# A change to a kernel

A Trainium2 kernel in raw Bass. Each change is traced through the code before it is run; then its result is given, and at the end why.

## The inputs

From the reference program:

~~~python
D_MODEL = 1024
BATCH = 1
SEQ = 512
DEPTH = 2
DEC_BATCH = 8
DEC_SEQ = 16
PAST_LEN = 512
CHUNK = 64
N_EVEN = (DEPTH + 1) // 2
N_ODD = DEPTH // 2
HEAD_DIM = 64
MIX_WIDTH = D_MODEL
FOX_WIDTH = MIX_WIDTH // 2
FOX_HEADS = FOX_WIDTH // HEAD_DIM
RW_WIDTH = MIX_WIDTH - FOX_WIDTH
RW_HEADS = RW_WIDTH // HEAD_DIM
W_LORA = 64
A_LORA = 64
G_LORA = 128
FOX_COLS = 3 * FOX_WIDTH + FOX_HEADS
RW_OFF_W = 3 * RW_WIDTH
RW_OFF_A = RW_OFF_W + W_LORA
RW_OFF_G = RW_OFF_A + A_LORA
RW_COLS = RW_OFF_G + G_LORA
EVEN_IN = FOX_COLS + RW_COLS
Q_BLOCK = 128
GM_CHUNK = 128
GM_GROUPS = 8
GM_WIDTH = D_MODEL
GM_GDIM = GM_WIDTH // GM_GROUPS
D_FF = 2816
FFN_RES_SCALE = 0.5
RMS_EPS = 1e-6
LN_EPS = 1e-5
GN_EPS = 64e-5
kernel_name = 'fox_rwkv7_gmlp_streaming_step'
~~~

The reference program's inputs, by name, type and shape:

~~~text
x_prompt: float32 [1, 512, 1024]
x_sample: float32 [8, 16, 1024]
cache_fox_k: float32 [1, 8, 512, 8, 64]
cache_fox_v: float32 [1, 8, 512, 8, 64]
cache_fox_logf: float32 [1, 8, 512, 8]
state_rwkv: float32 [1, 8, 8, 64, 64]
state_rwkv_shift: float32 [1, 8, 1, 1792]
norm_g: float32 [2, 6, 1024]
ffn_w_in: float32 [2, 2, 1024, 5632]
ffn_w_out: float32 [2, 2, 2816, 1024]
even_w_in: float32 [1, 1024, 3336]
fox_bf: float32 [1, 8]
rw_mu: float32 [1, 1792]
rw_w0: float32 [1, 512]
rw_w2: float32 [1, 64, 512]
rw_a0: float32 [1, 512]
rw_a2: float32 [1, 64, 512]
rw_g2: float32 [1, 128, 512]
rw_kk: float32 [1, 512]
rw_ka: float32 [1, 512]
rw_rk: float32 [1, 8, 64]
rw_ln_g: float32 [1, 512]
rw_ln_b: float32 [1, 512]
even_w_out: float32 [1, 1024, 1024]
gm_w_in: float32 [1, 1024, 2048]
gm_ln_g: float32 [1, 1024]
gm_ln_b: float32 [1, 1024]
gm_w_s: float32 [1, 8, 128, 128]
gm_b_s: float32 [1, 8, 128]
gm_w_out: float32 [1, 1024, 1024]
~~~

## The kernel

This version passes the check below. Parts that the changes do not touch are left out, as marked.

~~~python
import math
from contextlib import ExitStack
import concourse.bass as bass
from concourse import mybir
F32 = mybir.dt.float32
F32R = mybir.dt.float32r
ALU = mybir.AluOpType
ACT = mybir.ActivationFunctionType
AX = mybir.AxisListType.X
P = 128
D = 1024
KD = D // P
# ... lines 13 to 15 left out
TOK = TT * P
HALF = TOK // 2
# ... lines 18 to 36 left out
ATT = {"tri_ones": 512, "tri_streams": P, "causal": P}
def columns(table):
    at, out = 0, {}
    for name, n in table.items():
        out[name] = slice(at, at + n)
# ... lines 42 to 58 left out
RW_ACT = {
    "first": """
        tanh_w+ tanh_g+ kk_sq+ sig_w+ sig_a+ ts0 ts1 p+ p_inv+ gate+ ts2 ts3 log+ inverse+
    """.split(),
    "prompt": """
        tanh_w+ tanh_g+ t_first hi-- b_tok k_tok v_tok a_tok y1a2 y1b2 sig_w+ G y1a3 y1b3 sig_a+
        kk_sq+ gate+ y1a4 y1b4 y_sq- p+ p_inv+ y1a5 y1b5 log+ y_log- y1a6 y1b6 y_inverse- inverse+ W
# ... lines 66 to 115 left out
def build(nc, io):
    ctx = ExitStack()
    with ctx:
        def sb(name, shape, dt=F32):
            return ctx.enter_context(nc.sbuf_tensor(name, shape, dt))
        def sem(name):
            return ctx.enter_context(nc.semaphore(name))
        x = sb("x", [P, TT, D])
        y = sb("y", [P, TT, D])
        act_hi = sb("act_hi", [P, KD, TOK], F32R)
        act_lo = sb("act_lo", [P, KD, TOK], F32R)
        with ExitStack() as gated_stage:
            u_bias = gated_stage.enter_context(nc.sbuf_tensor("u_bias", [P, KD, TOK], F32))
        pair_raw = [sb(f"pair_raw{i}", [P, KD, P]) for i in range(2)]
# ... lines 130 to 146 left out
        ident = sb("ident", [P, P])
# ... lines 148 to 158 left out
        with ExitStack() as even:
            def eb(name, shape, dt=F32):
                return even.enter_context(nc.sbuf_tensor(name, shape, dt))
# ... lines 162 to 165 left out
            with ExitStack() as fox:
                def fb(name, shape, dt=F32):
                    return fox.enter_context(nc.sbuf_tensor(name, shape, dt))
# ... lines 169 to 172 left out
                esum, rsum = fb("esum", [P, 8]), fb("rsum", [P, 8])
# ... lines 174 to 185 left out
            with ExitStack() as wkv:
                def wb(name, shape, dt=F32):
                    return wkv.enter_context(nc.sbuf_tensor(name, shape, dt))
# ... lines 189 to 201 left out
        with ExitStack() as odd:
            def ob(name, shape):
                return odd.enter_context(nc.sbuf_tensor(name, shape, F32))
            u_cols = ob("u_cols", [P, KD, TOK])
            ws, ws_t = ob("ws", [P, KD, P]), ob("ws_t", [P, KD, P])
            ws_new, ws_new_t = ob("ws_new", [P, KD, P]), ob("ws_new_t", [P, KD, P])
            ln_g, ln_b = ob("ln_g", [P, D]), ob("ln_b", [P, D])
            bs, bs_new = ob("bs", [1, KD, P]), ob("bs_new", [1, KD, P])
            ln_stat = ob("ln_stat", [P, 7, TT])
            gain_cols = ob("gain_cols", [P, KD])
        gated = [xn[i].rearrange("p (g t) -> p g t", t=P) for i in range(2)]
        f_rows, c8 = xn_buf[0:FOXH, 0:TOK], xn_buf[0:FOXH, D:D + SEQ]
        c8_memory = nc.dram_tensor("forget_sums", [1, FOXH * SEQ], F32, kind="Internal").ap()
        att = {n: att_const[:, ATT_AT[n]] for n in ATT}
        tri_ones, tri_streams, causal = (att[n] for n in ("tri_ones", "tri_streams", "causal"))
        yflat = y[:, :, :].rearrange("p t d -> p (t d)")
        ktok = yflat[:, 0:TT * FOXW].rearrange("p (t c) -> p t c", c=FOXW)
        last_rows = yflat[0:9, 2560:2560 + 14 * P]
        prev = [norm_buf[:, D * i:D * i + 1 + TOK] for i in range(2)]
# ... lines 221 to 227 stand in the diff
        kt_cache = [pair_raw[i][:, :, :].rearrange("p (a k) c -> p a (k c)", a=2) for i in range(2)]
        prob2, prob_t2 = xn_buf[:, 0:TOK], xn_buf[:, TOK:2 * TOK]
        c_all, out2 = xn_buf[0:NSEQ * FOXH, 2 * TOK:3 * TOK], xn_buf[:, 3 * TOK:3 * TOK + P]
        rwc = {n: rw_const[:, RWC_AT[n]] for n in RWC if "reset" not in n}
        two_heads, eye, stream_rows = (rwc[n] for n in ("two_heads", "eye", "stream_rows"))
        def level_mask(lv):
            return rwc["levels"][:, (lv - 1) * HEAD:lv * HEAD]
        rows_raw = f_all[:, :, :].rearrange("p a b -> p (a b)")
        par_rows, shift_rows = rows_raw[0:42, 0:P], rows_raw[0:NSEQ * 14, P:2 * P]
        mu_shift, mu_rest = c8_buf[:, 0:14 * NSEQ].rearrange("p (i s) -> p i s", s=NSEQ), c8_buf[:, P:P + 14]
        t0, t5, t1, t3, t6, t7, t8 = (yflat[:, 512 * i:512 * i + 512] for i in range(7))
        t2_prompt = yflat[:, 3584:4104].rearrange("p (n c) -> p n c", c=1 + HEAD)
        t2_streams = yflat[:, 4104:4648].rearrange("p (n c) -> p n c", c=1 + NEW)
        prompt_state = state[1]
        gB_even, gK = (norm_buf[:, D * i:D * i + D].rearrange("p (h c) -> p h c", h=8) for i in range(2))
        gB = [gB_even, gB_odd]
        q_inv, t_inv, y1, lt_even = (norm_buf[:, 512 * i:512 * i + 512] for i in range(4, 8))
        lt_m = [lt_even, lt_odd]
        b_tok, k_tok, v_tok, a_tok = (xn_buf[:, 512 * i:512 * i + 512] for i in range(4))
        raw0, raw1 = (pair_raw[i][:, :, :].rearrange("p k c -> p (k c)") for i in range(2))
# ... lines 248 to 253 left out
        ps = ctx.enter_context(nc.psum_tensor("ps", [P, 8, 512], F32))
# ... lines 255 to 267 left out
        s_out = sem("outputs_summed")
        s_evict = sem("outputs_read")
        s_gpost = sem("g_post_loaded")
        s_gpre = sem("g_pre_loaded")
        s_sq = [sem("post_squares"), sem("pre_squares")]
        s_rt = [sem("post_root"), sem("pre_root")]
        s_rc = [sem("post_reciprocal"), sem("pre_reciprocal")]
        s_yg = [sem("y_times_gain_low"), sem("y_times_gain_high")]
        s_bias = sem("root_bias")
        s_xnew = sem("x_updated")
        s_xn = sem("xn_written")
        s_tr = sem("xn_transposed")
        s_ahi = sem("act_hi_written")
        s_alo = sem("act_lo_written")
        s_store, s_rsp = sem("y_stored"), sem("prompt_state_stored")
        s_f_raw, s_f_hi, s_f_split, s_f_mm = (sem(n) for n in ("f_raw_loaded", "f_hi_written", "f_split", "f_products"))
        s_att_const, s_z, s_fa, s_logf = (sem(n) for n in ("att_const_loaded", "f_logits", "f_functions", "logf_done"))
# ... lines 285 to 292 stand in the diff
        s_rwd, s_rwa, s_rwe, s_rwp = (sem(f"rw_{n}_steps") for n in ("dve", "act", "pe", "pool"))
        s_gm, s_ws0, s_wt, s_wt_read = (sem(n) for n in (
            "spatial_loaded", "ws_new_cleared", "spatial_turned", "spatial_read"))
        s_mean, s_vsq, s_vroot, s_vinv, s_offset, s_v, s_v_gain, s_v_new, s_new_v = (sem(n) for n in (
            "v_mean", "v_squares", "v_root", "v_inverse", "v_offset", "v_normalised", "new_v_times_gain", "new_v_done",
            "new_v_stored"))
        s_early, s_ub, s_ug, s_gu = (sem(n) for n in ("early_rows_loaded", "u_times_bias", "u_times_gain", "gain_part"))
        s_spatial, s_gated, s_ghi, s_glo = (sem(n) for n in ("spatial_products", "gated", "gated_hi", "gated_lo"))
        s_f_read, s_fall, s_call, s_callr = (sem(n) for n in (
            "f_rows_copied", "f_all_loaded", "c_all_summed", "c_all_read"))
        s_sel0, s_sel, s_qb0, s_qkn = (sem(n) for n in ("sel_all_cleared", "sel_all_set", "q_blocks_cleared", "qk_new_set"))
        s_kc = [sem(f"k_cache{i}_loaded") for i in range(2)]
        s_vc = [sem(f"v_cache{i}_loaded") for i in range(2)]
        s_tk, s_kta, s_ktd = (sem(n) for n in ("cache_turned", "kt01_read", "kt23_read"))
        s_sc2, s_mn2, s_ex2, s_rs2, s_pt2, s_ptr2 = (sem(n + "2") for n in (
            "scores", "minimum", "exponentials", "row_sum_inverse", "prob_turned", "prob_t_read"))
        s_o2, s_on2, s_ot2, s_oh2, s_ol2 = (sem(n + "2") for n in (
            "products", "products_scaled", "products_turned", "fox_hi", "fox_lo"))
        block = ctx.enter_context(nc.Block())
# ... lines 312 to 317 left out
        def sp_pair(sp, n, src_of):
            for c in range(2):
                sp.wait_ge(s_pair_lo[c], n + 1)
                sp.dma_start(pair_raw[c][:, :, :], src_of(c)).then_inc(s_pair_raw[c], 16)
# ... lines 322 to 335 left out
        def act_split_pair(act, c, n):
            act.wait_ge(s_pair_raw[c], (n + 1) * 16)
            act.wait_ge(s_pair_mm[c], n + 1)
            act.activation(pair_hi[c][:, :, :], pair_raw[c][:, :, :], ACT.Copy).then_inc(s_pair_hi[c], 1)
        def dve_split_pair(dve, c, n):
            dve.wait_ge(s_pair_hi[c], n + 1)
            dve.tensor_tensor(pair_lo[c][:, :, :], pair_raw[c][:, :, :], pair_hi[c][:, :, :].bitcast(F32),
                              ALU.subtract).then_inc(s_pair_lo[c], 1)
# ... lines 344 to 358 left out
        def dve_split_row(dve, i, base):
# ... lines 360 to 364 left out
            dve.tensor_tensor(row_lo[i % n][:, :], raw, row_hi[i % n][:, :].bitcast(F32),
                              ALU.subtract).then_inc(s_row_lo, 1)
        def pe_pair(pe, n):
            for c in range(2):
                pe.wait_ge(s_pair_lo[c], n + 2)
                pe.wait_ge(s_pair_read[c], n + 1)
                for k in range(KD):
                    for w, a in ((pair_hi, act_hi), (pair_hi, act_lo), (pair_lo, act_hi)):
                        for h in range(2):
                            mm = pe.matmul(ps[:, 2 * c + h, 0:HALF], w[c][:, k, :],
                                           a[:, k, h * HALF:(h + 1) * HALF],
                                           start=(k == 0 and w is pair_hi and a is act_hi),
# ... lines 377 to 383 left out
        def pe_first_pair(pe, n, m=None):
            for h in range(2):
                at = HALF if m is None else P * tiles_first(m)
                cols = slice(at, TOK) if h else slice(0, at)
                if m is not None:
                    pe.wait_ge(s_alo, 5 * m + (TT if h else tiles_first(m)))
                for c in range(2):
# ... lines 391 to 393 left out
                    for k in range(KD):
# ... lines 395 to 398 left out
                        for w, a in ((pair_hi, act_hi), (pair_hi, act_lo), (pair_lo, act_hi)):
                            mm = pe.matmul(ps[:, 2 * c + h, 0:cols.stop - cols.start], w[c][:, k, :], a[:, k, cols],
                                           start=(k == 0 and w is pair_hi and a is act_hi),
# ... lines 402 to 536 left out
        def dve_ffn(dve, f):
            for c in range(FF_CHUNKS):
                n0, r0, h0, g0 = ffn_counts(f"ffn{f}", c)
                hb = hid_base(f, c)
                def tile(j, last, m=None):
# ... lines 542 to 553 left out
                    dve.tensor_tensor(halves(hid_lo, j), hid[:, :, :], halves(hid_hi, j).bitcast(F32),
                                      ALU.subtract).then_inc(s_hid_lo, 1)
# ... lines 556 to 569 left out
                def evict(g, t):
# ... lines 571 to 575 left out
                    else:
                        dve.wait_ge(s_evict, g0 * TT + 1)
                        dve.tensor_tensor(dst, dst, ps[:, bank, :], ALU.add).then_inc(s_evict, 1)
# ... lines 579 to 604 left out
        def act_turned(act, m, t):
            act.wait_ge(s_tr, 5 * m + t + 1)
            b = TURN_BANKS[t]
            act.activation(act_hi[:, :, t * P:(t + 1) * P],
# ... lines 609 to 655 left out
        def dve_turned(dve, m, t):
            dve.wait_ge(s_ahi, 5 * m + t + 1)
            b = TURN_BANKS[t]
            cols = slice(t * P, (t + 1) * P)
            dve.tensor_tensor(act_lo[:, :, cols],
                              ps[:, b:b + 2, :].rearrange("p a (k c) -> p (a k) c", c=P),
                              act_hi[:, :, cols].bitcast(F32), ALU.subtract).then_inc(s_alo, 1)
# ... lines 663 to 675 left out
        def dve_norm(dve, m, scale, evict):
            dve.wait_ge(s_sq[0], 10 * (m - 1) + TT)
            dve.tensor_scalar(stat[:, 7, :], stat[:, 0, :], 1 / D / scale ** 2, RMS_EPS / scale ** 2,
                              ALU.mult, ALU.add).then_inc(s_bias, 1)
            dve.wait_ge(s_gpost, 16 * m)
            for s in range(TT):
# ... lines 682 to 695 left out
                dve.scalar_tensor_tensor(out=x[:, s, :], in0=y[:, s, :], scalar=stat[:, 2, s:s + 1],
                                         in1=x[:, s, :], op0=ALU.mult, op1=ALU.add).then_inc(s_xnew, 1)
# ... lines 698 to 708 left out
        def pe_turn(pe, m, t):
# ... lines 710 to 714 left out
            for k in range(KD):
                mm = pe.transpose(ps[:, b + k // 4, k % 4 * P:(k % 4 + 1) * P],
                                  xn[t % 2][:, k * P:(k + 1) * P], ident[:, :])
            mm.then_inc(s_tr, 1)
        def sp_norm_gains(sp, m):
            layer, i = divmod(m, 3)
            if m:
# ... lines 722 to 725 left out
                sp.dma_start(g_post[:, :], io["norm_g"][pl, 2 * pi + 1:2 * pi + 2, :].broadcast_to([P, D]))\
                  .then_inc(s_gpost, 16)
            if m < NORMS:
                if m:
                    sp.wait_ge(s_xn, 5 * m)
                sp.dma_start(g_pre[:, :], io["norm_g"][layer, 2 * i:2 * i + 1, :].broadcast_to([P, D]))\
# ... lines 732 to 735 left out
        def sp_even_in(sp):
# ... lines 737 to 739 left out
            sp.dma_start(bf_all[:, :], io["fox_bf"].broadcast_to([P, FOXH])).then_inc(s_f_raw, 16)
# ... lines 741 to 749 left out
            sp.dma_start(att_const[:, :], io["att_const"]).then_inc(s_att_const, 16)
# ... lines 751 to 758 left out
            for k in range(KD):
# ... lines 760 to 764 left out
                if 2 <= k < 6:
                    pair = slice(2 * SEQ * (k - 2), 2 * SEQ * (k - 1))
                    sp.dma_start(norm_buf[:, pair], c8_memory[:, pair].broadcast_to([P, 2 * SEQ])).then_inc(s_cr, 16)
        def pe_even_in(pe):
# ... lines 769 to 771 left out
            pe.transpose(ps[:, 5, 0:42], par_rows[:, :], ident[0:42, 0:42])
            pe.transpose(ps[:, 5, 128:240], shift_rows[:, :], ident[0:112, 0:112]).then_inc(s_par, 1)
            pe.wait_ge(s_f_split, 1)
            for h in range(2):
                cols = slice(h * HALF, (h + 1) * HALF)
                for k in range(KD):
                    for w, a in ((f_hi, act_hi), (f_hi, act_lo), (f_lo, act_hi)):
                        mm = pe.matmul(ps[0:FOXH, 6 + h, 0:HALF], w[:, k, :], a[:, k, cols],
                                       start=(k == 0 and w is f_hi and a is act_hi),
# ... lines 781 to 785 left out
            for t in range(TT):
                mm = pe.transpose(ps[:, 4, t * FOXH:(t + 1) * FOXH], f_rows[:, t * P:(t + 1) * P],
                                  ident[0:FOXH, 0:FOXH])
# ... lines 789 to 791 left out
            def turn_keys(t):
                if t >= 2:
                    pe.wait_ge(s_kt_read, t - 1)
                for p in range(4):
                    mm = pe.transpose(ps[:, 6 + t % 2, p * P:(p + 1) * P], qk[:, 4 + p, t * P:(t + 1) * P], ident[:, :])
# ... lines 797 to 799 left out
            pe.wait_ge(s_att_const, 16)
# ... lines 801 to 812 left out
            def turn_last(columns):
                for i in columns:
                    mm = pe.transpose(ps[0:9, 1 + i // 4 % 3, i % 4 * P:(i % 4 + 1) * P], last_cols[:, i, :], ident[:, :])
# ... lines 816 to 826 left out
            pe_rows(pe, KD, 1, r0, g0, act_hi, act_lo, beside_rows, pairs_read=n0 + NQK + NRW + 1)
# ... lines 828 to 884 left out
        def dve_even_in(dve):
            n0, r0, g0 = (before("even_in", i) for i in range(3))
            dve.wait_ge(s_f_hi, 1)
            dve.tensor_tensor(f_lo[:, :, :], f_raw[:, :, :], f_hi[:, :, :].bitcast(F32), ALU.subtract)\
# ... lines 889 to 910 left out
            dve.tensor_tensor(logf[:, :, :], ps[:, 4, 0:TT * FOXH].rearrange("p (t h) -> p t h", h=FOXH),
                              bf_all[:, :].rearrange("p (o h) -> p o h", o=1).broadcast_to([P, TT, FOXH]),
                              ALU.add).then_inc(s_z, 1)
# ... lines 914 to 917 left out
            dve.tensor_scalar(mu_rest, par[:, 0:14], -1.0, 1.0, ALU.mult, ALU.add)
            dve.tensor_tensor(mu_shift, ps[:, 5, 128:240].rearrange("p (s i) -> p i s", s=NSEQ),
                              par[:, 0:14].rearrange("p (i o) -> p i o", o=1).broadcast_to([P, 14, NSEQ]),
# ... lines 921 to 924 left out
            dve.scalar_tensor_tensor(out=logf[:, :, :], in0=logf[:, :, :], scalar=0.0, in1=f_tmp[:, :, :],
                                     op0=ALU.min, op1=ALU.subtract).then_inc(s_logf, 1)
# ... lines 927 to 929 left out
            for j in range(NRW):
# ... lines 931 to 941 left out
                for c in range(2):
# ... lines 943 to 947 left out
                    dve.scalar_tensor_tensor(out=halves(rw, i), in0=wide(2 * c), scalar=mu_rest[:, i:i + 1],
                                             in1=prev[c][:, 0:TOK].rearrange("p (a b) -> p a b", a=2),
                                             op0=ALU.mult, op1=ALU.add).then_inc(s_pair_read[c], 1)
# ... lines 951 to 963 left out
                    dve.tensor_copy(last_rows[:, 12 * P:14 * P], ps[0:9, 1, 0:2 * P]).then_inc(s_kt_read, 1)
            for t in (0, 2, 4):
                wait_output(dve, 0, t, KD, r0, g0)
                dve.tensor_copy(vtok[:, t, :], ps[:, EVEN_BANKS[t], :]).then_inc(s_evict, 1)
        def sp_even_outputs(sp):
            sp.wait_ge(s_evict, (before("even_in", 2) + 1) * TT + 1)
            store(sp, io["fv_p"][0, 0].rearrange("(t p) h d -> p t (h d)", p=P), vtok[:, 0:4, :])
            store(sp, io["fv_s"][0].rearrange("s t h d -> (s t) (h d)"), vtok[:, 4, :])
            sp.wait_ge(s_kt_read, TT)
            store(sp, io["fk_p"][0, 0].rearrange("(t p) h d -> p t (h d)", p=P), ktok[:, 0:4, :])
            store(sp, io["fk_s"][0].rearrange("s t h d -> (s t) (h d)"), ktok[:, 4, :])
            sp.wait_ge(s_kt_read, TT + 2)
            store(sp, io["rsh_p"][0, 0], last_rows[0:1, :])
            store(sp, io["rsh_s"][0].rearrange("s o c -> (s o) c"), last_rows[1:9, :])
            sp.wait_ge(s_logf, 1)
            store(sp, io["fl_p"][0, 0].rearrange("(t p) h -> p t h", p=P), logf[:, 0:4, :])
            store(sp, io["fl_s"][0].rearrange("s t h -> (s t) h"), logf[:, 4, :])
# ... lines 981 to 1017 stand in the diff
                        dve.wait_ge(s_pt, 2 * (n - 1))
                    dve.tensor_tensor_reduce(out=prob[n % 2][h][:, 0:kl], in0=ps[:, b + h, 0:kl],
# ... lines 1020 to 1053 stand in the diff
                if n >= 2:
                    pe.wait_ge(s_bs, 2 * n - 2)
# ... lines 1056 to 1074 stand in the diff
                pe.wait_ge(s_pta, n + 1)
                pe.wait_ge(s_ptd, n + 1)
                if n >= 2:
                    pe.wait_ge(s_ol, n - 1)
                for k in range(qt + 1):
                    for h in range(2):
                        mm = pe.matmul(ps[64 * h:64 * h + 64, 6 + n % 2, 0:P],
                                       vtok[:, k, p * P + 64 * h:p * P + 64 * h + 64],
                                       prob_t[h][:, k * P:(k + 1) * P], start=(k == 0), stop=(k == qt))
                mm.then_inc(s_o, 1)
# ... lines 1085 to 1093 stand in the diff
                    turn(n)
        flat = ps[:, :, :].rearrange("p b c -> p (b c)")
        def sp_streams(sp):
            sp.wait_ge(s_par, 1)
            for b in range(NSEQ):
                sp.dma_start(f_all[:, :, FOXH * b:FOXH * b + FOXH],
                             io["cache_fox_logf"][0, b].rearrange("(t p) h -> p t h", p=P)).then_inc(s_fall, 16)
            sp.wait_ge(s_store, sum(stores))
            sp.dma_start(new_mask, io["new_mask"].rearrange("p (b c) -> p b c", c=P)).then_inc(s_att_const, 16)
            for b in range(NSEQ):
                slot = b % 2
                if b == 1:
                    sp.wait_ge(s_ol, PSTEPS)
                if b == 2:
                    sp_rwkv_loads(sp)
                if b >= 2:
                    sp.wait_ge(s_tk, 2 * (b - 1))
                sp.dma_start(k_cache[slot], io["cache_fox_k"][0, b].rearrange("(t p) h d -> p t (h d)", p=P))\
# ... lines 1112 to 1116 left out
        def pe_streams(pe):
            def keys(b):
# ... lines 1119 to 1122 left out
                for p in range(4):
# ... lines 1124 to 1127 left out
                    for k in range(4):
                        mm = pe.transpose(ps[:, p, k * P:(k + 1) * P], k_cache[b % 2][:, k, p * P:(p + 1) * P],
                                          ident[:, :])
                    if p % 2:
                        mm.then_inc(s_tk, 1)
            def forgets():
                pe.wait_ge(s_fall, 16 * NSEQ)
                rows = slice(0, NSEQ * FOXH)
# ... lines 1136 to 1142 left out
            def scores(b):
                pe.wait_ge(s_kta, b + 1)
                pe.wait_ge(s_ktd, b + 1)
                for p in range(4):
                    pe.matmul(ps[32 * p:32 * p + 32, 4, :], q_blocks[:, b, p, :], kt_cache[p // 2][:, p % 2, :],
                              start=True, stop=False, skip_group_check=True)
                for p in range(4):
                    pe.matmul(ps[32 * p:32 * p + 32, 5, 0:P], q_blocks[:, b, p, :], k_new[:, p, :],
                              start=True, stop=False, skip_group_check=True)
                pe.matmul(ps[:, 4, :], sel_all[:, b, :], c_all[:, 0:SEQ], start=False, stop=True, skip_group_check=True)
                pe.matmul(ps[:, 5, 0:P], sel_all[:, b, :], c_all[:, SEQ:TOK], start=False, stop=False,
                          skip_group_check=True)
                pe.matmul(ps[:, 5, 0:P], ident[:, :], new_mask[:, b, :], start=False, stop=True,
                          skip_group_check=True).then_inc(s_sc2, 1)
            def turn(b):
# ... lines 1158 to 1161 left out
                for k in range(5):
                    mm = pe.transpose(flat[:, 6 * 512 + k * P:6 * 512 + (k + 1) * P], prob2[:, k * P:(k + 1) * P],
                                      ident[:, :])
# ... lines 1165 to 1174 left out
            def turn_out(b):
                pe.wait_ge(s_on2, b + 1)
                pe.transpose(ps[:, 7, P:2 * P], out2, ident[:, :]).then_inc(s_ot2, 1)
            pe.wait_ge(s_ol, PSTEPS)
            pe.wait_ge(s_att_const, 32)
# ... lines 1180 to 1184 left out
            scores(0)
            for b in range(NSEQ):
# ... lines 1187 to 1191 left out
                if b + 1 < NSEQ:
                    scores(b + 1)
# ... lines 1194 to 1199 left out
        def act_streams(act):
# ... lines 1201 to 1211 left out
            def turned(b):
                act.wait_ge(s_pt2, b + 1)
                if b:
                    act.wait_ge(s_o2, b)
                act.activation(prob_t2[:, :], flat[:, 6 * 512:6 * 512 + TOK], ACT.Copy).then_inc(s_ptr2, 1)
            def outputs(b):
                act.wait_ge(s_ot2, b + 1)
                act.activation(diagonal(act_hi, 0, b), products(0), ACT.Copy)
                act.activation(diagonal(act_hi, 1, b), products(1), ACT.Copy).then_inc(s_oh2, 1)
# ... lines 1221 to 1224 left out
            for b in range(NSEQ):
                if b:
                    outputs(b - 1)
                if b + 1 < NSEQ:
                    keys(b + 1)
                turned(b)
                if b + 1 < NSEQ:
                    soft(b + 1)
            outputs(NSEQ - 1)
        def dve_streams(dve):
# ... lines 1235 to 1244 left out
            def scaled(b):
# ... lines 1246 to 1249 left out
                dve.tensor_scalar(out2, ps[:, 3, 0:P], rsum[:, 0:1], None, ALU.mult).then_inc(s_on2, 1)
            def total(b):
# ... lines 1252 to 1254 left out
                dve.reciprocal(rsum[:, 0:1], esum[:, 0:1]).then_inc(s_rs2, 1)
            def outputs(b):
                dve.wait_ge(s_oh2, b + 1)
                for h in range(2):
                    ins = dve.tensor_tensor(diagonal(act_lo, h, b), products(h), diagonal(act_hi, h, b).bitcast(F32),
                                            ALU.subtract)
                ins.then_inc(s_ol2, 1)
# ... lines 1262 to 1264 left out
            for b in range(NSEQ):
                if b:
                    outputs(b - 1)
# ... lines 1268 to 1273 left out
            outputs(NSEQ - 1)
# ... lines 1275 to 1281 left out
        def pool_streams(pool):
# ... lines 1283 to 1286 left out
            for h in range(2):
                rows = slice(64 * h, 64 * h + 64)
# ... lines 1289 to 1293 left out
            pool.tensor_copy(logf_all[:, :].rearrange("p (b h) -> p b h", b=NSEQ),
                             logf[:, 4:5, :].broadcast_to([P, NSEQ, FOXH]))
# ... lines 1296 to 1298 left out
        def stretch(v, n, c):
            return v.rearrange("p (k o) -> p k o", o=1).broadcast_to([P, n, c])
        def same(v, n):
            return v.rearrange("p (o c) -> p o c", o=1).broadcast_to([P, n, v.shape[-1]])
        def head(j, h):
            return slice(P * j + HEAD * h, P * j + HEAD * h + HEAD)
        def part(n):
            return slice(HEAD * n, HEAD * n + HEAD)
        def columns_of(X):
            return slice(P * X, P * X + P)
# ... lines 1309 to 1395 left out
        def act_inverse(act, X, step):
            act.wait_ge(s_rwa, A["log", X])
            step(act.activation(t7, t7, ACT.Exp, scale=-0.5), "inverse+")
        def dve_kkr(dve, X, step):
            step(dve.tensor_tensor(F4(t6), mixed(X, 4, 8), stretch(p_kk, 4, P), ALU.mult), "kkr+")
        def dve_sig_g(dve, X, step):
            dve.wait_ge(s_rwa, A["tanh_g", X])
            step(dve.tensor_scalar(sig_g[:, :], sig_g[:, :], 0.5, 0.5, ALU.mult, ALU.add), "sig_g+")
        def dve_scan(dve, X, step):
            dve.wait_ge(s_rwa, A["sig_w", X])
            step(dve.tensor_scalar(t0, t0, DECAY, DECAY, ALU.mult, ALU.add), "e+")
            dve.wait_ge(s_rwd, V["e", X])
            step(dve.tensor_tensor_scan(t1, reset_s if X == LAST else reset_p, t0, 0.0, ALU.mult, ALU.add), "scan+")
        def dve_kmod(dve, X, step):
# ... lines 1410 to 1412 left out
            step(dve.scalar_tensor_tensor(out=F4(t8), in0=F4(t5), scalar=-1.0, in1=stretch(p_ka, 4, P),
                                          op0=ALU.add, op1=ALU.mult), "ka+")
            dve.wait_ge(s_rwd, V["ka", X])
            step(dve.scalar_tensor_tensor(out=F4(t8), in0=F4(t8), scalar=1.0, in1=mixed(X, 4, 8),
                                          op0=ALU.add, op1=ALU.mult), "kmod+")
# ... lines 1418 to 1430 left out
        def dve_abar(dve, X, step):
            t2, n = decays(X)
            dve.wait_ge(s_rwa, A["inverse", X])
# ... lines 1434 to 1438 left out
        def dve_bhat(dve, X, step):
            step(dve.scalar_tensor_tensor(out=t6, in0=t5, scalar=1.0, in1=t6, op0=ALU.add, op1=ALU.mult), "kka+")
# ... lines 1441 to 1450 left out
        def pe_lora_wa(pe, X, step):
# ... lines 1452 to 1454 left out
            for p in range(4):
                c = slice(p * P, (p + 1) * P)
# ... lines 1457 to 1459 left out
        def pe_lora_g(pe, X, step):
# ... lines 1461 to 1463 left out
            for p in range(4):
                c = slice(p * P, (p + 1) * P)
# ... lines 1466 to 1474 left out
        def pe_bonus(pe, X, step):
            pe.wait_ge(s_rwd, V["floor", X])
            pe.wait_ge(s_rwp, L["rk", X])
            for p in range(4):
                c = slice(p * P, (p + 1) * P)
                mm = pe.matmul(ps[:, 7, c], thrk[:, p, :], t9[:, c], start=True, stop=True)
            step(mm, "bonus+")
        def pe_states_turn(pe, j, step):
            pe.wait_ge(s_st, 16 * 8)
            for s in range(NSEQ):
                for h in range(2):
                    mm = pe.matmul(ps[part(h), j, part(s)], state_raw[part(h), j, s, :], ident[part(h), part(h)],
# ... lines 1487 to 1553 left out
        def pe_grams_and_turns(pe, X, step):
            def turn(src, bank):
                for p in range(4):
                    mm = pe.transpose(ps[:, bank, p * P:(p + 1) * P], src[:, p, :], ident[:, :])
                return mm
            pe.wait_ge(s_rwd, V["q_unit", X])
            for hh in range(8):
                for c in range(2):
                    mm = pe.matmul(ps[part(c), 2, part(hh)], q_inv[part(c), part(hh)], ident[part(c), part(c)],
# ... lines 1563 to 1722 left out
        def pe_rwkv_streams(pe):
# ... lines 1724 to 1728 left out
            for j, h, hh in each_head():
                mm = pe.matmul(ps[part(h), 5, part(j)], state[0][part(h), part(j)], ident[part(h), part(h)],
# ... lines 1731 to 1755 left out
            for j, h, hh in each_head():
                for c in range(2):
                    mm = pe.matmul(ps[part(c), h, part(j)], F4(u_state)[part(h), j, part(c)], ident[part(h), part(h)],
# ... lines 1759 to 1771 left out
            def rows(k, tiles=range(TT)):
                pe.wait_ge(s_row_lo, r0 + k + 3)
                for t in tiles:
                    row_products(pe, KD, r0, act_hi, act_lo, 0, k, t)
# ... lines 1776 to 1795 left out
            def state_turn(j):
                pe.wait_ge(s_rwd, V[f"s{j}", X])
                for s in range(NSEQ):
                    for h in range(2):
                        mm = pe.matmul(ps[part(h), SO_BANK[j], part(s)], streams_state[part(h), j, s, :],
                                       ident[part(h), part(h)], start=True, stop=True)
# ... lines 1802 to 1867 left out
        def act_y_hi(act, X, step, name):
            act.wait_ge(s_rwd, V["y_gate", X])
            step(act.activation(act_hi[:, 4:8, columns_of(X)], F4(centred(X)[0]), ACT.Copy), name)
# ... lines 1871 to 1952 left out
        def dve_q(dve, X, step):
# ... lines 1954 to 1956 left out
            step(dve.tensor_tensor(H8(q_inv), H8(q_inv), same(eye, 8), ALU.add), "q_unit+")
# ... lines 1958 to 1962 left out
        def dve_tn(dve, X, step, lv):
# ... lines 1964 to 1968 left out
            step(dve.tensor_tensor(t_inv, t_inv, ps[:, 2, :], ALU.add), f"tn{lv}")
        def dve_qn(dve, X, step, lv):
            dve.wait_ge(s_rwe, E[f"qn{lv}", X])
            dve.wait_ge(s_rwd, V["q_unit" if lv == 2 else f"qn{lv - 1}", X])
            step(dve.tensor_tensor(q_inv, q_inv, ps[:, 3, :], ALU.add), f"qn{lv}")
        def dve_yc(dve, X, step, bank, name):
# ... lines 1975 to 1978 left out
            step(dve.scalar_tensor_tensor(out=centred(X)[0], in0=ps[:, bank, :], scalar=-1 / HEAD, in1=y_t,
                                          op0=ALU.mult, op1=ALU.add), name)
# ... lines 1981 to 1984 left out
        def dve_y_bonus(dve, X, step, name):
            dve.wait_ge(s_rwa, A["y_affine", X])
            dve.wait_ge(s_rwd, V["bonus", X])
            step(dve.tensor_tensor(centred(X)[0], centred(X)[0], bonus[X % 3][:, :], ALU.add), name)
# ... lines 1989 to 1991 left out
        def dve_lo(dve, X, step, name):
            dve.wait_ge(s_rwd, V["y_gate", X])
            dve.wait_ge(s_rwa, A["hi", X])
            step(dve.tensor_tensor(act_lo[:, 4:8, columns_of(X)], F4(centred(X)[0]), act_hi[:, 4:8, columns_of(X)].bitcast(F32),
                                   ALU.subtract), name)
# ... lines 1997 to 1999 left out
        def dve_state(dve, X, step, c):
# ... lines 2001 to 2006 left out
            step(dve.tensor_tensor(new, old, ps[:, 4 + c, 0:256], ALU.add), f"sadd{c}")
            dve.wait_ge(s_rwd, V[f"sadd{c}", X])
            step(dve.tensor_tensor(F4(new), F4(new), p_end[X % 2][:, 0:8].rearrange("p (j c) -> p j c", c=2)
                                   [:, :, c:c + 1].broadcast_to([P, 4, HEAD]), ALU.mult), f"s{c}")
# ... lines 2011 to 2048 left out
        def dve_rwkv_streams(dve):
# ... lines 2050 to 2068 left out
            step(dve.tensor_tensor(F4(y_t).rearrange("p j (c t) -> p c j t", c=2),
                                   F4(y_state).rearrange("p j (c t) -> p c j t", c=2),
                                   ps[:, 6:8, 0:256].rearrange("p c (j t) -> p c j t", j=4), ALU.add), "yt")
# ... lines 2072 to 2074 left out
            def state_add(j):
                S = streams_state[:, j, :, :]
                dve.wait_ge(s_rwe, E[f"su{j}", X])
                step(dve.tensor_tensor(S.rearrange("p (c q) v -> p c q v", c=2), S.rearrange("p (c q) v -> p c q v", c=2),
                                       ps[:, 2:4, 0:256].rearrange("p c (q v) -> p c q v", q=4), ALU.add), f"sadd{j}")
                dve.wait_ge(s_rwd, V[f"sadd{j}", X])
                step(dve.tensor_tensor(S, S, p_end[X % 2][:, NSEQ * j:NSEQ * j + NSEQ]
                                       .rearrange("p (s o) -> p s o", o=1).broadcast_to([P, NSEQ, HEAD]), ALU.mult),
# ... lines 2083 to 2115 left out
        def over_streams(a, n):
            return a.rearrange("p (h o v) -> p h o v", h=n, o=1).broadcast_to([P, n, 4, HEAD])
        def streams_mask(n):
            return stream_rows.rearrange("p (o s u) -> p o s u", o=1, u=1).broadcast_to([P, n, 4, HEAD])
# ... lines 2120 to 2134 left out
        def pool_rwkv_streams(pool):
# ... lines 2136 to 2139 left out
            for h in range(2):
                ins = pool.tensor_tensor(spread_v[:, 4 * h:4 * h + 4, :, :],
                                         v_tok.rearrange("p (j h v) -> p j h v", j=4, h=2)[:, :, h:h + 1, :]
                                         .broadcast_to([P, 4, 4, HEAD]), streams_mask(4), ALU.mult)
# ... lines 2144 to 2155 left out
        def pe_mixer_out(pe, stage, m, first=0):
            pe_rows(pe, KD, OUT_N, before(stage, 1), before(stage, 2), act_hi, act_lo, lambda k: None, m, first)
# ... lines 2158 to 2192 left out
        def sp_gmlp(sp):
# ... lines 2194 to 2200 left out
            for b in range(NSEQ):
                at = slice(NEW * b, NEW * b + NEW)
# ... lines 2203 to 2206 left out
            sp.dma_start(ln_g[:, :], io["gm_ln_g"].broadcast_to([P, D])).then_inc(s_gm, 16)
            sp.dma_start(ln_b[:, :], io["gm_ln_b"].broadcast_to([P, D])).then_inc(s_gm, 16)
# ... lines 2209 to 2236 left out
        def pe_gmlp(pe):
# ... lines 2238 to 2242 left out
            def turn_spatial(w, bank, groups):
                for n, g in enumerate(groups):
                    mm = pe.transpose(ps[:, bank + n // 4, n % 4 * P:(n % 4 + 1) * P], w[:, g, :], ident[:, :])
# ... lines 2246 to 2283 left out
            def v_products(g, k, t):
                row_products(pe, KD, r0, act_hi, act_lo, g, k, t)
# ... lines 2286 to 2310 left out
            def head(rows, t):
                pe.wait_ge(s_glo, t + 1)
                for k in rows:
                    if t == 0:
                        pe.wait_ge(s_row_lo, r1 + k + 3)
                    row_products(pe, KD, r1, act_hi, act_lo, 0, k, t)
# ... lines 2317 to 2330 left out
        def act_gmlp(act):
# ... lines 2332 to 2372 left out
            def hi(t):
                act.wait_ge(s_gated, t + 1)
                act.activation(act_hi[:, :, t * P:(t + 1) * P], gated[t % 2], ACT.Copy).then_inc(s_ghi, 1)
# ... lines 2376 to 2407 left out
        def dve_gmlp(dve):
# ... lines 2409 to 2436 left out
            for i, bank in enumerate((2, 3)):
                bias = ps[:, bank, :].rearrange("p (g n t) -> p g n t", g=4, n=1).broadcast_to([P, 4, TT - 1, P])
# ... lines 2439 to 2447 left out
            for t in range(TT):
                cols = slice(t * P, (t + 1) * P)
                dve.tensor_tensor(u_cols[:, :, cols], u_cols[:, :, cols], stretch(gain_cols[:, :], KD, P), ALU.mult)\
# ... lines 2451 to 2453 left out
            def mean(t):
                dve.wait_ge(s_evict, (g0 + 1) * TT + t + 2)
                dve.tensor_scalar(ln_stat[:, 2, t:t + 1], ln_stat[:, 0, t:t + 1], ln_stat[:, 1, t:t + 1], -1 / D,
                                  ALU.add, ALU.mult).then_inc(s_mean, 1)
            def inverse(n, tiles):
                at = slice(tiles[0], tiles[-1] + 1)
                dve.wait_ge(s_vroot, n + 1)
                dve.reciprocal(ln_stat[:, 5, at], ln_stat[:, 4, at]).then_inc(s_vinv, 1)
                dve.wait_ge(s_mean, tiles[-1] + 1)
                dve.wait_ge(s_vinv, n + 1)
                dve.tensor_tensor(ln_stat[:, 6, at], ln_stat[:, 2, at], ln_stat[:, 5, at], ALU.mult).then_inc(s_offset, 1)
            def times_u(t):
                cols = slice(t * P, (t + 1) * P)
# ... lines 2467 to 2470 left out
                dve.tensor_tensor(gated[t % 2], u_cols[:, :, cols],
                                  flat[:, SPATIAL_BANK[t] * 512:SPATIAL_BANK[t] * 512 + 1024]
                                  .rearrange("p (g t) -> p g t", g=GROUPS), ALU.mult).then_inc(s_gu, 1)
            def plus_bias(t):
                cols = slice(t * P, (t + 1) * P)
                dve.wait_ge(s_gu, t + 1)
                dve.tensor_tensor(gated[t % 2], gated[t % 2], u_bias[:, :, cols], ALU.add).then_inc(s_gated, 1)
            def lo(t):
                cols = slice(t * P, (t + 1) * P)
                dve.wait_ge(s_ghi, t + 1)
                dve.tensor_tensor(act_lo[:, :, cols], gated[t % 2], act_hi[:, :, cols].bitcast(F32),
                                  ALU.subtract).then_inc(s_glo, 1)
            for t in FIRST:
                mean(t)
            inverse(0, FIRST)
# ... lines 2486 to 2494 left out
            inverse(1, SECOND)
# ... lines 2496 to 2512 left out
            dve.tensor_tensor(v_new, v_new, ln_b[:, :], ALU.add).then_inc(s_v_new, 1)
# ... lines 2514 to 2517 left out
        @block.sync
# ... lines 2519 to 2543 left out
            for t in range(TT):
                sp.wait_ge(s_xnew, 5 * (NORMS - 1) + t + 1)
                if t < TT - 1:
                    store(sp, io["y_prompt"][0, t * P:(t + 1) * P, :], x[:, t, :])
                else:
                    store(sp, io["y_sample"].rearrange("s t d -> (s t) d"), x[:, t, :])
            sp.wait_ge(s_store, sum(stores))
        @block.gpsimd
        def _(pool):
            pool.memset(ident[:, :], 0.0).then_inc(s_const, 1)
            pool.memset(eps[:, 0:1], RMS_EPS).then_inc(s_const, 1)
            pool.memset(eps[:, 2:3], GN_EPS)
            pool.memset(eps[:, 3:4], LN_EPS)
            pool.memset(ones[:, :], 1.0)
            pool.memset(eps[:, 1:2], 0.0).then_inc(s_const, 1)
            pool.wait_ge(s_const, 3)
            pool.affine_select(out=ident[:, :], in_=ident[:, :], compare_op=ALU.not_equal, fill=1.0,
                               base=0, pattern=[[-1, P]], channel_multiplier=1).then_inc(s_const, 1)
# ... lines 2562 to 2567 stand in the diff
            pool_rwkv_streams(pool)
            for m in (2, 3, 4):
                pool_norm(pool, m)
            pool.wait_ge(s_xnew, 5 * 4)
            pool.memset(ws_new[:, :, :], 0.0).then_inc(s_ws0, 1)
            pool_norm(pool, 5)
            pool_norm(pool, 6)
        @block.scalar
        def _(act):
            act.sem_inc(s_pair_read[0], 1)
            act_first_norm(act)
            act_ffn(act, 0, 1)
            act_norm(act, 1, 0.5, 4)
            act_even_in(act)
            act_prompt(act)
            act_streams(act)
            act_rwkv_first(act)
            for X in range(4):
# ... lines 2586 to 2598 left out
        @block.vector
# ... lines 2600 to 2621 left out
        @block.tensor
# ... lines 2623 to 2649 left out
def att_constants():
# ... lines 2651 to 2655 left out
    c[:, ATT_AT["causal"]] = np.where(t <= s, 0, 1e30)
    new = [np.where((t // NEW == b) & (t % NEW <= s % NEW), 0, 1e30) for b in range(NSEQ)]
    return c, np.concatenate(new, 1).astype(np.float32)
def rw_constants():
# ... lines 2660 to 2662 left out
    for name, chunk in (("tril_p", HEAD), ("tril_s", NEW)):
        block = s // chunk == t // chunk
        c[:, RWC_AT[name]] = np.concatenate([block & (s < t), block & (s <= t)], 1)
# ... lines 2666 to 2695 left out
~~~

## The check

Each version is built for the chip and then run in the instruction-level simulator with its race detector on. The run must end, and the outputs must be finite and agree with the reference within bounds. A version can fail by a data race, a semaphore race, a deadlock, NaN or inf, wrong values, a read of memory that it has not written, or a refusal by the build. The simulator fills memory that was never written with NaN and refuses most reads of bytes that still belong to an earlier tile. The race detector takes semaphore waits and drains, with what follows from them, as order. Queue order serves between TensorE's matmuls and transposes, except in the row-tile case below; on another engine it does not order a compute instruction's write after an earlier compute instruction's read, whatever the distance. It also counts as data races, when nothing orders them, two engines on one PSUM bank and 32-partition quadrant, reads included; two matmuls from different row tiles of one tiling mode into one bank and quadrant; and two Pool instructions in which different Q7 cores both read or both write the same 16 partitions, the cores being counted from each operand's start partition. A wait on an engine's compute instruction covers its earlier compute instructions. Most reads of SBUF or PSUM bytes last written under another tensor's name are refused, padding included.

## Change 1, to the kernel above

~~~diff
--- before.py
+++ after.py
@@ -221,7 +221,6 @@
         c_rows = norm_buf[:, :].rearrange("p (h c) -> p h c", c=SEQ)
         prob = [[xn_buf[:, 1024 * i + 512 * h:1024 * i + 512 * h + 512] for h in range(2)] for i in range(2)]
         prob_t = [pair_raw[h][:, 0:4, :].rearrange("p k c -> p (k c)") for h in range(2)]
-        sum_diag = [pair_raw[0][:, 4 + 2 * i:6 + 2 * i, :] for i in range(2)]
         new_mask = yflat[:, 4096:5120].rearrange("p (b c) -> p b c", c=P)
         k_cache, v_cache = ([buf[:, 2048 * i:2048 * i + 2048].rearrange("p (a c) -> p a c", c=FOXW)
                              for buf in (yflat, norm_buf)] for i in range(2))
@@ -285,8 +284,9 @@
         s_last, s_kt, s_kt_read = (sem(n) for n in ("last_cols_copied", "k_turned", "k_read"))
         s_mu0, s_mu, s_mx = sem("prev_zeroed"), sem("mu_rest_set"), [sem(f"prev{i}_scaled") for i in range(2)]
         s_c, s_c8, s_c8_stored, s_cr = (sem(n) for n in ("c_summed", "c8_copied", "c8_stored", "c_rows_loaded"))
-        s_sc, s_bs, s_ex, s_rs, s_dg = (sem(n) for n in (
-            "scores", "scores_with_bias", "exponentials", "row_sum_inverse", "sum_diagonals"))
+        s_sc, s_bs, s_ex, s_rs, s_mask, s_nd, s_np = (sem(n) for n in (
+            "scores", "scores_with_bias", "exponentials", "row_sum_inverse", "diagonal_masked", "first_head_normalised",
+            "second_head_normalised"))
         s_pt, s_pta, s_ptd, s_o, s_oh, s_ol = (sem(n) for n in (
             "prob_turned", "prob_t_by_act", "prob_t_by_dve", "fox_out", "fox_hi", "fox_lo"))
         s_rwc, s_parl, s_par, s_st = (sem(n) for n in ("rw_loaded", "rw_rows_loaded", "rw_parameters", "states_loaded"))
@@ -981,37 +981,37 @@
         PSTEPS = 16
         def pstep(n):
             p, qt = divmod(n, 4)
-            return p, qt, (qt + 1) * P, 2 - 2 * (n % 2)
+            return p, 3 - qt, (4 - qt) * P, 2 - 2 * (n % 2)
         def act_prompt(act):
             def exponentials(n):
                 p, qt, kl, b = pstep(n)
                 for h in range(2):
                     act.wait_ge(s_bs, 2 * n + h + 1)
                     if n >= 2:
-                        act.wait_ge(s_dg, n - 1)
+                        act.wait_ge(s_rs, n - 1)
                     act.activation(prob[n % 2][h][:, 0:kl], prob[n % 2][h][:, 0:kl], ACT.Exp,
                                    bias=nmax[:, b + h:b + h + 1], scale=-1.0,
                                    accum_out=esum[:, b + h:b + h + 1]).then_inc(s_ex, 1)
             exponentials(0)
+            exponentials(1)
             for n in range(PSTEPS + 1):
                 if n >= 1:
                     p, qt, kl, b = pstep(n - 1)
                     act.wait_ge(s_o, n)
                     act.activation(act_hi[:, p, qt * P:(qt + 1) * P], ps[:, 6 + (n - 1) % 2, 0:P], ACT.Copy)\
                        .then_inc(s_oh, 1)
-                if n + 1 < PSTEPS:
-                    exponentials(n + 1)
                 if n < PSTEPS:
                     p, qt, kl, b = pstep(n)
                     act.wait_ge(s_pt, 2 * n + 1)
                     if n >= 1:
                         act.wait_ge(s_o, n)
                     act.activation(prob_t[0][:, 0:kl], ps[:, 4, 0:kl], ACT.Copy).then_inc(s_pta, 1)
+                if n + 2 < PSTEPS:
+                    exponentials(n + 2)
         def dve_prompt(dve):
             def biased(n):
                 p, qt, kl, b = pstep(n)
-                if n % 4 == 0:
-                    dve.wait_ge(s_cr, 16 * (p + 1))
+                dve.wait_ge(s_mask, n + 1)
                 for h in range(2):
                     dve.wait_ge(s_sc, 2 * n + h + 1)
                     if n >= 2:
@@ -1020,34 +1020,67 @@
                                              in1=c_rows[:, 2 * p + h, 0:kl], scale=1.0, scalar=3e38,
                                              op0=ALU.add, op1=ALU.min,
                                              accum_out=nmax[:, b + h:b + h + 1]).then_inc(s_bs, 1)
-            def diagonals(n):
+            def inverse(n):
                 b = pstep(n)[3]
                 dve.wait_ge(s_ex, 2 * n + 2)
+                if n >= 2:
+                    dve.wait_ge(s_nd, n - 1)
+                    dve.wait_ge(s_np, n - 1)
                 dve.reciprocal(rsum[:, b:b + 2], esum[:, b:b + 2]).then_inc(s_rs, 1)
+            def normalised(n):
+                p, qt, kl, b = pstep(n)
                 dve.wait_ge(s_rs, n + 1)
-                dve.tensor_tensor(sum_diag[n % 2], ident[:, :].rearrange("p (o c) -> p o c", o=1)
-                                  .broadcast_to([P, 2, P]),
-                                  rsum[:, b:b + 2].rearrange("p (h o) -> p h o", o=1).broadcast_to([P, 2, P]),
-                                  ALU.mult).then_inc(s_dg, 1)
+                dve.tensor_scalar(prob[n % 2][0][:, 0:kl], prob[n % 2][0][:, 0:kl], rsum[:, b:b + 1], None, ALU.mult)\
+                   .then_inc(s_nd, 1)
+            def turned(n):
+                p, qt, kl, b = pstep(n)
+                dve.wait_ge(s_pt, 2 * n + 2)
+                if n >= 1:
+                    dve.wait_ge(s_o, n)
+                dve.tensor_copy(prob_t[1][:, 0:kl], ps[:, 5, 0:kl]).then_inc(s_ptd, 1)
+            def outputs(n):
+                p, qt, kl, b = pstep(n)
+                cols = slice(qt * P, (qt + 1) * P)
+                dve.wait_ge(s_oh, n + 1)
+                dve.tensor_tensor(act_lo[:, p, cols], ps[:, 6 + n % 2, 0:P], act_hi[:, p, cols].bitcast(F32),
+                                  ALU.subtract).then_inc(s_ol, 1)
             biased(0)
-            diagonals(0)
+            inverse(0)
+            normalised(0)
+            biased(1)
+            inverse(1)
             for n in range(PSTEPS + 1):
+                if n < PSTEPS:
+                    turned(n)
                 if n + 1 < PSTEPS:
-                    biased(n + 1)
+                    normalised(n + 1)
+                if n + 2 < PSTEPS:
+                    biased(n + 2)
                 if n >= 1:
-                    p, qt, kl, b = pstep(n - 1)
-                    cols = slice(qt * P, (qt + 1) * P)
-                    dve.wait_ge(s_oh, n)
-                    dve.tensor_tensor(act_lo[:, p, cols], ps[:, 6 + (n - 1) % 2, 0:P],
-                                      act_hi[:, p, cols].bitcast(F32), ALU.subtract).then_inc(s_ol, 1)
-                if n < PSTEPS:
-                    p, qt, kl, b = pstep(n)
-                    dve.wait_ge(s_pt, 2 * n + 2)
-                    if n >= 1:
-                        dve.wait_ge(s_o, n)
-                    dve.tensor_copy(prob_t[1][:, 0:kl], ps[:, 5, 0:kl]).then_inc(s_ptd, 1)
+                    outputs(n - 1)
+                if n + 2 < PSTEPS:
+                    inverse(n + 2)
+        def pool_prompt(pool):
+            def mask(n):
+                p, qt, kl, b = pstep(n)
+                if n % 4:
+                    pool.wait_ge(s_bs, 2 * n)
+                else:
+                    pool.wait_ge(s_cr, 16 * (p + 1))
+                block = c_rows[:, 2 * p:2 * p + 2, qt * P:kl]
+                pool.tensor_tensor(block, block, causal.rearrange("p (o c) -> p o c", o=1).broadcast_to([P, 2, P]),
+                                   ALU.add).then_inc(s_mask, 1)
+            def normalised(n):
+                p, qt, kl, b = pstep(n)
+                pool.wait_ge(s_rs, n + 1)
+                pool.tensor_scalar(prob[n % 2][1][:, 0:kl], prob[n % 2][1][:, 0:kl], rsum[:, b + 1:b + 2], None, ALU.mult)\
+                    .then_inc(s_np, 1)
+            pool.wait_ge(s_att_const, 16)
+            mask(0)
+            for n in range(PSTEPS):
                 if n + 1 < PSTEPS:
-                    diagonals(n + 1)
+                    mask(n + 1)
+                normalised(n)
         def pe_prompt(pe):
             def scores(n):
                 p, qt, kl, b = pstep(n)
@@ -1056,19 +1089,16 @@
                 for h in range(2):
                     rows = slice(64 * h, 64 * h + 64)
                     pe.matmul(ps[:, b + h, 0:kl], qk[rows, p, qt * P:(qt + 1) * P], qk[rows, 4 + p, 0:kl],
-                              start=True, stop=False)
-                for h in range(2):
-                    pe.matmul(ps[:, b + h, qt * P:kl], ident[:, :], causal, start=False, stop=True)\
-                      .then_inc(s_sc, 1)
+                              start=True, stop=True).then_inc(s_sc, 1)
             def turn(n):
                 p, qt, kl, b = pstep(n)
-                pe.wait_ge(s_dg, n + 1)
                 for h in range(2):
+                    pe.wait_ge(s_np if h else s_nd, n + 1)
                     if n:
                         pe.wait_ge(s_ptd if h else s_pta, n)
                     for k in range(qt + 1):
-                        mm = pe.matmul(ps[:, 4 + h, k * P:(k + 1) * P], prob[n % 2][h][:, k * P:(k + 1) * P],
-                                       sum_diag[n % 2][:, h, :], start=True, stop=True)
+                        mm = pe.transpose(ps[:, 4 + h, k * P:(k + 1) * P], prob[n % 2][h][:, k * P:(k + 1) * P],
+                                          ident[:, :])
                     mm.then_inc(s_pt, 1)
             def outputs(n):
                 p, qt, kl, b = pstep(n)
@@ -1085,9 +1115,10 @@
             pe.wait_ge(s_kt_read, TT + 2)
             scores(0)
             pe.wait_ge(s_evict, (before("even_in", 2) + 1) * TT + 1)
+            scores(1)
             for n in range(PSTEPS + 1):
-                if n + 1 < PSTEPS:
-                    scores(n + 1)
+                if n + 2 < PSTEPS:
+                    scores(n + 2)
                 if n >= 1:
                     outputs(n - 1)
                 if n < PSTEPS:
@@ -2562,6 +2593,7 @@
             pool_norm(pool, 1)
             pool_fox_setup(pool)
             pool_streams(pool)
+            pool_prompt(pool)
             pool_rwkv_first(pool)
             for X in range(4):
                 pool_rwkv_tile(pool, X)
~~~

### Trace

1. The diff, in order.
- `sum_diag` (upper half of `pair_raw[0]`) goes.
- `s_dg` becomes `s_mask`, `s_nd`, `s_np`.
- `pstep` returns qt as 3, 2, 1, 0 with kl 512 to 128; score banks b stay 2 or 0.
- ACT runs `exponentials` two steps ahead and waits on `s_rs` for `esum`.
- DVE gets `inverse`, `normalised` (head 0, in place), `turned`, `outputs`, in a new order.
- Pool gets `pool_prompt`: `mask` adds `causal` into `c_rows`; `normalised` scales head 1.
- PE drops the causal matmuls, makes `turn` true transposes, and issues scores two steps ahead.
- Pool calls `pool_prompt` after `pool_streams`.

2. Is the mask mathematically the same? `c_rows[:, 2p:2p+2, qt*P:kl]` is one [P,2,128] block; `causal` is [P,128] broadcast over two heads. The old product with `ident` added `causal[i,j]` unchanged, so the orientation stays. The mask persists in `c_rows`. For p=0, n=0 masks columns 384:512, n=1 masks 256:384 and reads 0:384 only, n=3 masks and reads 0:128. No later step of a pair reads a block masked earlier. The descending order is what makes this right, and 1e30 stays under the 3e38 clamp.

3. Can `mask` write under a DVE read? `mask(1)` waits `s_bs` 2, both heads of `biased(0)`, which read columns 256:384. `mask(4)` waits only `s_cr` 32, but it touches heads 2 and 3, which no earlier step read. `mask(15)` waits 30, i.e. `biased(14)`. DVE waits `s_mask` n+1, and Pool's wait on `s_cr` carries the DMA order over; the counts 16, 32, 48, 64 are those DVE used to wait for. This closes.

4. `causal` on Pool: `pool.wait_ge(s_att_const, 16)`. The second increment comes from the `new_mask` DMA, issued after all the stores, including `last_rows`, whose values come from PE beyond its own wait for 16. The first load has therefore landed before the second starts, so 16 cannot be made of mixed parts.

5. Legality on Pool: `c_rows`, `causal`, `xn_buf` and `rsum` are all SBUF, as the Trainium skill's PSUM page requires of GpSimd. All operands start at partition 0, so Q7 core k keeps its own partitions in both new instructions. `mask` and `normalised` touch different tensors, and consecutive masks touch disjoint blocks.

6. `prob` slots. `biased(2)` overwrites slot 0 after `s_pt` 2, set by PE turns that waited `s_nd` 1 and `s_np` 1; both in-place scalings are then over. `exponentials(2)` follows `s_bs` 5 and 6. `normalised(n)` on DVE waits `s_rs` n+1, and DVE issued that reciprocal after `s_ex` 2n+2; Pool gets the same through `s_rs`. First writes: `biased(0)` covers `f_rows` and `biased(1)` overlaps `c8`; both now stand behind `s_mask`, itself behind `s_cr` 16, which follows the stored `c8`.

7. Small columns. `inverse(2)` rewrites `rsum[:, 2:4]`, read by DVE and Pool at step 0; it waits `s_nd` 1 and `s_np` 1. `exponentials(2)` rewrites `esum[:, 2:4]` after `s_rs` 1. `biased(2)` rewrites `nmax[:, 2:4]`, read by `exponentials(0)`; DVE has passed `s_ex` 2 in `inverse(0)`. For n=15, `inverse(15)` waits 14 and 14, which is step 13. Each pair has its wait.

8. PSUM. `scores(2)` rewrites banks 2 and 3 after `s_bs` 2. Banks 4 and 5: `turn(n)` waits `s_pta` and `s_ptd` n. Banks 6 and 7: `outputs(n)` waits `s_ol` n-1, set after DVE read the bank of n-2, itself after ACT. No two engines meet in a bank. `prob_t` is rewritten only after `s_o` n.

9. Scores of h=0 and h=1 come from different row tiles but into banks b and b+1. Each now increments `s_sc` itself. Could h=1 finish first and meet the wait of h=0? The tensor engine page of the Trainium skill says matmuls start and end in program order even across tiles, so count 2n+1 belongs to h=0. Closed as far as the chip goes; how the detector counts this is the residual risk.

10. The first step is now qt=3. `scores(0)` reads queries 384:512 and keys 0:512, where it used to need 128 of each. It stands behind `s_kt_read` TT+2, after all five key turns. `outputs(0)` reads `vtok` tiles 0 to 3; PE has waited for the full count `(... + 1) * TT + 1` of `s_evict`, which covers every tile. `scores(1)` takes banks 0 and 1 after that same wait, as before.

11. Deadlock, first trips. Pool `mask(0)`; DVE `biased(0)`, bs 2; ACT ex 2; DVE rs 1, nd 1; Pool `mask(1)` at bs 2, then np 1. DVE `biased(1)`, bs 4; ex 4; rs 2. PE `scores(2)` at bs 2, `turn(0)`, pt 2. DVE ptd 1, nd 2; Pool `mask(2)` at bs 4; `biased(2)`, bs 6; ACT pta 1, `exponentials(2)`, ex 6; `inverse(2)`, rs 3. PE `scores(3)` at bs 4, `outputs(0)`, o 1, `turn(1)` with nd 2 and np 2. ACT oh 1, pta 2; DVE `turned(1)`, `biased(3)` at mask 4 (bs 6), then `outputs(0)`, ol 1.

12. Middle and last. At trip n=8, PE `outputs(7)` waits ol 6, which is DVE `outputs(5)` at trip 6; DVE `turned(8)` waits pt 18 and o 8, both reachable. At n=14 DVE runs `turned(14)`, `normalised(15)`, `outputs(13)`. PE `outputs(15)` waits ol 14, given by that last call. Pool's n=15 does only `normalised(15)` at rs 16. Everything drains.

13. Pool placement. `pool_streams` stands before `pool_prompt`; its waits are left out. Its printed operation (copying `logf`) uses data made before the prompt steps. `pool_rwkv_first` is now delayed, and no printed prompt wait depends on it. Any hidden use of `s_dg` or `sum_diag` cannot be seen.

14. After the prompt, slot 1 of the caches overwrites `norm_buf` after `s_ol` 16, which follows every mask and bias; the stream scores on PE wait for 16 too, ordering `esum`, `rsum` and `xn_buf`.

15. Weighing: no printed line leaves a fault. The riskiest new access is Pool's in-place write into `c_rows`, closed by `pool.wait_ge(s_bs, 2 * n)` with the descending qt. What remains is the hidden waits of `pool_streams` and the per-head `s_sc` increments. The forecast is a pass.

Verdict before the run: it passes the check (chance of passing: 80 in 100).

### Result

The version failed with a semaphore race.

~~~text
SemaphoreRace: Pool (I-1042) waits for semaphore $161 c_rows_loaded >= 16, which can be met by SP (I-296) (incremented it to 16) and also by SP (I-302) (incremented it to 48): on hardware the wait may pass after either.
~~~

## Trying a fix

The message concerns `pool.wait_ge(s_cr, 16 * (p + 1))` in `mask(0)`: Pool wants 16, which I-296 reaches, but I-302, which took the count to 48, is ordered neither after that wait nor after the counted increments. `sp_even_in` adds 16 at each of k = 2, 3, 4, 5, so 64 in all. Increments of two transfers in flight can mix into 16. The old wait stood on DVE, behind its work on the input rows, which likely ordered it after the later loads; the change moved it to Pool, which has no such history. Equal counts in step 3 therefore do not close it. One repair is a count that no partial mix can reach. Waiting once for 64 leaves nothing uncounted and also replaces the waits for 32 and 48 in `mask(4)` and `mask(8)`.

~~~diff
--- before.py
+++ after.py
@@ -1066,6 +1066,4 @@
                 if n % 4:
                     pool.wait_ge(s_bs, 2 * n)
-                else:
-                    pool.wait_ge(s_cr, 16 * (p + 1))
                 block = c_rows[:, 2 * p:2 * p + 2, qt * P:kl]
                 pool.tensor_tensor(block, block, causal.rearrange("p (o c) -> p o c", o=1).broadcast_to([P, 2, P]),
@@ -1077,4 +1075,5 @@
                     .then_inc(s_np, 1)
             pool.wait_ge(s_att_const, 16)
+            pool.wait_ge(s_cr, 16 * 4)
             mask(0)
             for n in range(PSTEPS):
~~~

All four loads must land to give 64, so the wait has one meaning, and every later mask, and DVE through `s_mask`, inherits it. The four DMAs belong to `sp_even_in`, before any prompt work, so the longer wait should close no cycle. The remaining risks are a hidden increment of `s_cr`, Pool's `s_att_const` wait for 16 ahead of the `new_mask` load, and the delayed `pool_rwkv_first`. None shows a printed fault, so a pass is likelier. Chance of passing: 82 in 100.

The patched version passed the check.

The run confirms that waiting for all four loads removes the race; it was not run on a chip. The patch cures the fault. It gives up any overlap of the first masks with the loads for k = 3 to 5; a semaphore for each load would keep that. "Pool, which has no such history" rests, like the DVE history, on left-out lines. The printed code shows no second place to mend.

## Why change 1 failed

For a wait for at least a count of DMA increments, a DMA's increment that it did not count is safe only when ordered after the wait, or after the increments that it counted, unless the waiting engine was already ordered after increments that meet the count. The Trainium skill's DMA page gives the reason: with two DMAs in flight on one semaphore, early engine completions of the later one can fill the count.

What let the same counts pass on DVE before the change is not printed.

On a chip, `mask(0)` could add `causal` to columns that have not landed, and the load would then overwrite the sum. The skill page supports that harm; not run.

The trace in hindsight. Step 3 went wrong. It accepted `pool.wait_ge(s_cr, 16 * (p + 1))` with "Pool's wait on `s_cr` carries the DMA order over" and "the counts 16, 32, 48, 64 are those DVE used to wait for". It assumed that a count which served DVE serves Pool too, and that 16 identifies the first load.

Step 4 asked the right question of `s_att_const`, whether 16 can be mixed from two loads, but the trace never asked it of `s_cr`. The printed `if 2 <= k < 6:` with one `.then_inc(s_cr, 16)` per trip shows four loads on one semaphore, and no line of `pool_prompt` before the first wait for it orders Pool against the later loads.

Steps 9 and 15 put part of the remaining risk on the `s_sc` increments. The message does not name them, and the patched version keeps them unchanged. Step 15's "no printed line leaves a fault" was false for the same reason as step 3.

To carry over. When a change adds a wait on a semaphore shared by several DMAs, or moves one to another engine, check whether a partial count can be filled by a later load; only the full total, a waiting engine already ordered after the loads that it needs, or a proven order of the later loads after the wait or after the counted ones, names what has landed.
